# A change to a kernel

A Trainium2 kernel in Tile. Each change is traced through the code before it is run; then its result is given, and at the end why.

## The inputs

From the reference program:

~~~python
D_MODEL = 2048
BATCH = 1
SEQ = 1024
DEPTH = 1
HEAD_DIM = 64
N_Q_HEADS = D_MODEL // 128
N_KV_HEADS = 4
Q_PER_KV = N_Q_HEADS // N_KV_HEADS
ATTN_W = N_Q_HEADS * HEAD_DIM
KV_W = N_KV_HEADS * HEAD_DIM
WINDOW = 128
BLOCK = 128
SSM_W = D_MODEL // 2
GROUP = 16
N_GROUPS = SSM_W // GROUP
STATE = 64
IN_SIZES = (ATTN_W, KV_W, KV_W, ATTN_W, SSM_W, SSM_W, D_MODEL, D_MODEL)
IN_W = sum(IN_SIZES)
NORM_EPS = 1e-6
kernel_name = "hybrid_swa_sink_s5_gated_merge"
_drawn_inputs = setup_inputs
def setup_inputs(seed: int = 0) -> dict:
    key = jax.random.key(seed)
    ks = jax.random.split(key, 20)
    f32 = jnp.float32
    n = jnp.arange(STATE, dtype=f32)
    x = jax.random.normal(ks[0], (BATCH, SEQ, D_MODEL), f32)
    norm_w = 1.0 + 0.02 * jax.random.normal(ks[1], (D_MODEL,), f32)
    w_in = jax.random.normal(ks[2], (D_MODEL, IN_W), f32) * D_MODEL ** -0.5
    q_norm_w = 1.0 + 0.02 * jax.random.normal(ks[3], (HEAD_DIM,), f32)
    k_norm_w = 1.0 + 0.02 * jax.random.normal(ks[4], (HEAD_DIM,), f32)
    sinks = jax.random.normal(ks[5], (N_Q_HEADS,), f32)
    w_attn_proj = jax.random.normal(ks[6], (ATTN_W, D_MODEL), f32) * ATTN_W ** -0.5
    A_re = -0.5 + 0.01 * jax.random.normal(ks[7], (N_GROUPS, STATE), f32)
    A_im = math.pi * n[None, :] + 0.01 * jax.random.normal(ks[8], (N_GROUPS, STATE), f32)
    log_dt = jax.random.uniform(ks[9], (N_GROUPS,), f32, math.log(1e-3), math.log(1e-1))
    b_scale = (2.0 * GROUP) ** -0.5
    B_re = jax.random.normal(ks[10], (N_GROUPS, STATE, GROUP), f32) * b_scale
    B_im = jax.random.normal(ks[11], (N_GROUPS, STATE, GROUP), f32) * b_scale
    c_scale = (2.0 * STATE) ** -0.5
    C_re = jax.random.normal(ks[12], (N_GROUPS, GROUP, STATE), f32) * c_scale
    C_im = jax.random.normal(ks[13], (N_GROUPS, GROUP, STATE), f32) * c_scale
    D_skip = jax.random.normal(ks[14], (N_GROUPS, GROUP), f32)
    w_glu = jax.random.normal(ks[15], (SSM_W, 2 * SSM_W), f32) * SSM_W ** -0.5
    b_glu = 0.01 * jax.random.normal(ks[16], (2 * SSM_W,), f32)
    w_ssm_proj = jax.random.normal(ks[17], (SSM_W, D_MODEL), f32) * SSM_W ** -0.5
    w_out = jax.random.normal(ks[18], (D_MODEL, D_MODEL), f32) * D_MODEL ** -0.5
    return {"x": x, "norm_w": norm_w, "w_in": w_in, "q_norm_w": q_norm_w,
            "k_norm_w": k_norm_w, "sinks": sinks, "w_attn_proj": w_attn_proj,
            "A_re": A_re, "A_im": A_im, "log_dt": log_dt, "B_re": B_re, "B_im": B_im,
            "C_re": C_re, "C_im": C_im, "D_skip": D_skip, "w_glu": w_glu,
            "b_glu": b_glu, "w_ssm_proj": w_ssm_proj, "w_out": w_out}
def setup_inputs(seed=0):
    import zlib
    import numpy as np
    out = dict(_drawn_inputs(seed))
    spreads = {}
    factors = {'norm_w': 8.0,
     'q_norm_w': 8.0,
     'k_norm_w': 8.0,
     'sinks': 120.986,
     'A_re': 64.0,
     'A_im': 64.0,
     'log_dt': 64.0,
     'B_re': 64.0,
     'B_im': 64.0,
     'C_re': 64.0,
     'C_im': 64.0,
     'b_glu': 56.206}
    for name, (base, spread) in spreads.items():
        noise = np.random.default_rng([zlib.crc32(name.encode()), seed]).standard_normal(out[name].shape)
        drawn = base * np.exp(spread * noise) if base else spread * noise
        out[name] = __import__('jax').numpy.asarray(drawn.astype(out[name].dtype))
    for name, factor in factors.items():
        out[name] = (out[name] * factor).astype(out[name].dtype)
    return out
~~~

## The kernel

This version passes the check below. Parts that the changes do not touch are left out, as marked.

~~~python
import math
from contextlib import ExitStack
import numpy as np
import concourse.bass as bass
import concourse.tile as tile
from concourse import mybir
F32 = mybir.dt.float32
F32R = mybir.dt.float32r
I32 = mybir.dt.int32
U32 = mybir.dt.uint32
AF = mybir.ActivationFunctionType
ALU = mybir.AluOpType
AX = mybir.AxisListType
PSUM = bass.MemoryType.PSUM
DRAM = bass.MemoryType.DRAM
D = 2048
T = 1024
TH = 512
KT = 16
KC = 8
NG = 64
GB = 16
NCH = 128
NEG = -1e30
MAGIC = 12582912.0
RSQ = 1597463007.0
def _build(nc, tc, I, OUT, ctx):
    V, S, G, PE = nc.vector, nc.scalar, nc.gpsimd, nc.tensor
    cp = ctx.enter_context(tc.tile_pool(name="c", bufs=1))
    wp = ctx.enter_context(tc.tile_pool(name="w", bufs=2))
    hp = ctx.enter_context(tc.tile_pool(name="h", bufs=16))
    sp = ctx.enter_context(tc.tile_pool(name="s", bufs=3))
    pm = ctx.enter_context(tc.tile_pool(name="pm", bufs=3, space=PSUM))
    dp = ctx.enter_context(tc.tile_pool(name="d", bufs=1, space=DRAM))
# ... lines 35 to 43 stand in the diff
    def const(name, shape, pool=cp):
        t = pool.tile(list(shape), F32, name="c_" + name, bufs=1)
        nc.gpsimd.dma_start(t, I[name])
        return t
    nw = cp.tile([128, KT], F32, name="nw")
    nc.scalar.dma_start(nw, I["nw"])
    def load_const_r(name, shape):
        raw = sp.tile(list(shape), F32, tag="ev", name="cr_" + name)
        nc.gpsimd.dma_start(raw, I[name])
        t = atp.tile(list(shape), F32R, name="c_" + name, bufs=1)
        V.tensor_copy(t, raw)
        return t
    rstd = [cp.tile([128, TH], F32, name=f"rstd{h}") for h in range(2)]
    def split(src, hi, lo, src2=None):
        S.copy(hi, src)
        V.tensor_tensor(lo, src if src2 is None else src2, hi.bitcast(F32), op=ALU.subtract)
    def rsqrt(y, s, t):
        yi = y.bitcast(I32)
        V.tensor_scalar(yi, s.bitcast(I32), 1, None, op0=ALU.logical_shift_right)
        V.tensor_scalar(yi, yi, -1.0, RSQ, op0=ALU.mult, op1=ALU.add)
        for _ in range(3):
            V.tensor_tensor(t, y, y, op=ALU.mult)
            V.scalar_tensor_tensor(t, t, -0.5, s, op0=ALU.mult, op1=ALU.mult)
            V.scalar_tensor_tensor(y, t, 1.5, y, op0=ALU.add, op1=ALU.mult)
    def load_x(kt, h, tag="x", q=None):
        t = sp.tile([128, TH], F32, tag=tag, bufs=2 if tag == "x" else 3, name="x")
        (q or nc.sync).dma_start(t, I["xT"][kt, :, h * TH:(h + 1) * TH])
        return t
    def load_w(src, parts=1, hi=None, lo=None):
        raw = wp.tile([128, KC, 128], F32, tag="raw", name="wraw")
        if hi is None:
            hi = wp.tile([128, KC, 128], F32R, tag="whi", name="whi")
            lo = wp.tile([128, KC, 128], F32R, tag="wlo", name="wlo")
        for i in range(parts):
            k = slice(i * KC // parts, (i + 1) * KC // parts)
            nc.sync.dma_start(raw[:, k], src[:, k])
            split(raw[:, k], hi[:, k], lo[:, k])
        return hi, lo
    def proj(srcs, rh, rl, done=None):
        if done is not None:
            return done
        ps = pm.tile([128, TH], F32, tag="m", name="ps")
        last = len(srcs) * KC - 1
        for ci, src in enumerate(srcs):
            with tc.high_priority():
                hi, lo = load_w(src)
            for kk in range(KC):
                kt = ci * KC + kk
                PE.matmul(ps, hi[:, kk, :], rh[kt], start=(kt == 0), stop=False)
                PE.matmul(ps, hi[:, kk, :], rl[kt], start=False, stop=False)
            for kk in range(KC):
                kt = ci * KC + kk
                PE.matmul(ps, lo[:, kk, :], rh[kt], start=False, stop=(kt == last))
            yield
        return ps
    def win(n):
        return [I["w_in"][n, :, c * KC:(c + 1) * KC, :] for c in range(2)]
    def hT_tiles():
        return ([hp.tile([128, TH], F32R, tag="hh", name="hh") for _ in range(KT)],
                [hp.tile([128, TH], F32R, tag="hl", name="hl") for _ in range(KT)])
    def build_raw(h):
        hh, hl = [], []
        for kt in range(KT):
            x = load_x(kt, h, tag="ld" if kt % 2 else "x")
            a = hp.tile([128, TH], F32R, tag="hh", name="hh")
            b = hp.tile([128, TH], F32R, tag="hl", name="hl")
            S.activation(a, x, AF.Identity, scale=nw[:, kt:kt + 1])
            V.scalar_tensor_tensor(b, x, nw[:, kt:kt + 1], a.bitcast(F32), op0=ALU.mult, op1=ALU.subtract)
            hh.append(a)
            hl.append(b)
        return hh, hl
    def build_h(h):
        hh, hl = [], []
        for kt in range(KT):
            x = load_x(kt, h, tag="ld" if kt % 2 else "x")
            a = hp.tile([128, TH], F32R, tag="hh", name="hh")
            b = hp.tile([128, TH], F32R, tag="hl", name="hl")
            t = sp.tile([128, TH], F32, tag="ev", name="hn")
            V.scalar_tensor_tensor(t, x, nw[:, kt:kt + 1], rstd[h], op0=ALU.mult, op1=ALU.mult)
            split(t, a, b)
            hh.append(a)
            hl.append(b)
        return hh, hl
    def stats_close(h, acc, ps):
        PE.matmul(ps, onesD, acc, start=True, stop=True)
        s = sp.tile([128, TH], F32, tag="ev", name="ms")
        V.tensor_scalar(s, ps, 1e-6, None, op0=ALU.add)
        t = sp.tile([128, TH], F32, tag="ev", name="nt")
        rsqrt(rstd[h], s, t)
    def sigmoids(n0, dst, hh, hl, scale, a, b):
        for n in range(a, b):
            ps = yield from proj(win(n0 + n), hh, hl)
            sg = sp.tile([128, TH], F32, tag="ev", name="sg")
            V.tensor_tensor(sg, ps, scale, op=ALU.mult)
            S.activation(sg, sg, AF.Sigmoid)
            nc.gpsimd.dma_start(dst[n], sg)
    def gate(n0, dst, hh, hl, scale, by=None):
        for n in range(8):
            ps = yield from proj(win(n0 + n), hh, hl)
            sg = sp.tile([128, TH], F32, tag="ev", name="sg")
            x = sp.tile([128, TH], F32, tag="ev", name="gx")
            V.tensor_tensor(x, ps, scale, op=ALU.mult)
            S.activation(sg, x, AF.Sigmoid)
            V.tensor_tensor(sg, x, sg, op=ALU.mult)
            if by is not None:
                o = sp.tile([128, TH], F32, tag="ld", name="go")
                nc.sync.dma_start(o, by[n])
                V.tensor_tensor(sg, sg, o, op=ALU.mult)
            nc.gpsimd.dma_start(dst[n], sg)
    def uproj(h, hh, hl, done=(), early=0):
        for n in range(8):
            ps = yield from proj(win(12 + n), hh, hl, done[n] if n < len(done) else None)
            if n < early:
                raw = b0.tile([128, TH], F32, tag="x0", bufs=10, name="ur")
                S.copy(raw, ps)
                ps = raw
            ut = sp.tile([128, 8, 64], F32, tag="ev", name="ut")
            src = ps.rearrange("p (c j) -> p j c", j=8)
            V.tensor_tensor(ut, src, rstd[h].rearrange("p (c j) -> p j c", j=8), op=ALU.mult)
            nc.gpsimd.dma_start(UD[n, :, :, 64 * h:64 * h + 64].rearrange("j p c -> p j c"), ut)
    b0 = tc.alloc_tile_pool(name="b0", bufs=1)
# ... lines 165 to 180 left out
        a = hp.tile([128, TH], F32R, tag="hh", name="hh")
        b = hp.tile([128, TH], F32R, tag="hl", name="hl")
        S.activation(a, x, AF.Identity, scale=nw[:, kt:kt + 1])
# ... lines 184 to 187 left out
    def first(kt, n):
        hi, lo = w[n, kt // KC]
# ... lines 190 to 205 left out
    bg = const("bg", (128, 16))
    ps = p0.tile([128, TH], F32, tag="st", bufs=2, name="ps_st")
# ... lines 208 to 215 left out
                sq = sp.tile([128, TH], F32, tag="ev", name="sq")
# ... lines 217 to 219 left out
        ps = p0.tile([128, TH], F32, tag="st", bufs=2, name="ps_st")
        stats_close(1, acc, ps)
    KH, KL, VT, QS, RQ = [None] * 2, [None] * 2, [None] * 2, {}, {}
    def evac(ps, out, h):
        V.tensor_tensor(out, ps, rstd[h], op=ALU.mult)
    def squares(xn):
        sq = atp.tile([128, TH], F32, tag="wk", bufs=4, name="qsq")
        S.activation(sq, xn, AF.Square)
        a = atp.tile([128, TH], F32R, tag="wk", bufs=4, name="sqh")
        b = atp.tile([128, TH], F32R, tag="wk", bufs=4, name="sql")
        split(sq, a, b)
        return a, b
    def kvq(h, hh, hl):
        KH[h] = atp.tile([128, 4, TH], F32R, tag="kh", name="kh")
        KL[h] = atp.tile([128, 2, TH], F32R, tag="kl", name="kl")
        VT[h] = atp.tile([128, 4, 4, 128], F32R, tag="vt", name="vt")
        for p in range(2):
            ps = yield from proj(win(p), hh, hl)
# ... lines 238 to 240 left out
            pk = pa.tile([128, TH], F32, tag="aux", name="pk")
            PE.matmul(pk, blk, a, start=True, stop=False)
            PE.matmul(pk, blk, b, start=False, stop=True)
            s = sp.tile([128, TH], F32, tag="ev", name="ks")
            V.tensor_scalar(s, pk, 1e-6, None, op0=ALU.add)
            y = sp.tile([128, TH], F32, tag="ev", name="ky")
            t = sp.tile([128, TH], F32, tag="ev", name="kt")
            rsqrt(y, s, t)
            kk = atp.tile([128, TH], F32, tag="wk", bufs=4, name="kk")
            V.tensor_tensor(kk, kn, y, op=ALU.mult)
            V.tensor_scalar(kk, kk, kw[:, 0:1], None, op0=ALU.mult)
            e, o = KH[h][:, 2 * p, :], KH[h][:, 2 * p + 1, :]
            S.copy(e[0:64], kk[0:64])
            S.copy(e[64:128], kk[0:64])
            S.copy(o[64:128], kk[64:128])
            S.copy(o[0:64], kk[64:128])
            V.tensor_tensor(KL[h][0:64, p, :], kk[0:64], e[0:64].bitcast(F32), op=ALU.subtract)
            V.tensor_tensor(KL[h][64:128, p, :], kk[64:128], o[64:128].bitcast(F32), op=ALU.subtract)
        for p in range(2):
            ps = yield from proj(win(2 + p), hh, hl)
            vn = atp.tile([128, TH], F32, tag="wk", bufs=4, name="vn")
            evac(ps, vn, h)
            pv = pa.tile([128, 4, 128], F32, tag="aux", name="pvt")
            for b in range(4):
                PE.transpose(pv[:, b, :], vn[:, b * 128:(b + 1) * 128], ident)
            pv4 = pv.rearrange("t b (k d) -> t b k d", k=2)
            split(pv4, VT[h][:, :, 2 * p:2 * p + 2, 0:64], VT[h][:, :, 2 * p:2 * p + 2, 64:128])
        for p in range(2):
            for r in range(4):
                ps = yield from proj(win(4 + 4 * p + r), hh, hl)
# ... lines 271 to 273 left out
                if r == 0:
                    pq = pa.tile([128, TH], F32, tag="aux", name="pq")
                c0 = 128 - 2 * r
                PE.matmul(pq, sel[:, c0:c0 + 128], a, start=(r == 0), stop=False)
                PE.matmul(pq, sel[:, c0:c0 + 128], b, start=False, stop=(r == 3))
                e = atp.tile([128, TH], F32R, tag="qs", bufs=10, name="qe")
                o = atp.tile([128, TH], F32R, tag="qs", bufs=10, name="qo")
                S.activation(e[0:64], qn[0:64], AF.Identity, scale=w8[0:64, 0:1])
                S.activation(o[64:128], qn[64:128], AF.Identity, scale=w8[64:128, 0:1])
                V.scalar_tensor_tensor(e[64:128], qn[0:64], w8[0:64, 0:1], e[0:64].bitcast(F32),
                                       op0=ALU.mult, op1=ALU.subtract)
                V.scalar_tensor_tensor(o[0:64], qn[64:128], w8[64:128, 0:1], o[64:128].bitcast(F32),
                                       op0=ALU.mult, op1=ALU.subtract)
                QS[h, p, r, 0], QS[h, p, r, 1] = e, o
            sq = atp.tile([8, TH], F32, tag="rqs", bufs=1, name="rqs")
            S.copy(sq, pq[0:8])
            pt = pa.tile([128, 4, 128], F32, tag="aux", name="prq")
            for b in range(4):
                PE.transpose(pt[:, b, 0:8], sq[:, b * 128:(b + 1) * 128], ident[0:8, 0:8])
            s = atp.tile([128, 4, 8], F32, tag="rs", bufs=2, name="rs")
            V.tensor_scalar(s, pt[:, :, 0:8], 1e-6, None, op0=ALU.add)
            y = atp.tile([128, 4, 8], F32, tag="rq", bufs=4, name="rq")
            t = atp.tile([128, 4, 8], F32, tag="rt", bufs=2, name="rt")
            rsqrt(y, s, t)
            RQ[h, p] = y
    def attention(h):
        for p in range(2):
            for b in range(4):
                ao = atp.tile([128, 4, 128], F32, tag="ao", name="ao")
                for e in range(2):
                    yield from attention_block(h, p, b, e, ao)
                nc.gpsimd.dma_start(
                    AOD[h][4 * p:4 * p + 4, :, b * 128:(b + 1) * 128].rearrange("r c t -> c r t"), ao)
    def attention_block(h, p, b, e, ao):
        kv = 2 * p + e
        prev = (h, b - 1) if b else (h - 1, 3)
# ... lines 310 to 327 stand in the diff
        else:
            S.copy(sc, psc[:, :, 0:128])
        V.copy_predicated(sc, maskq.unsqueeze(1).to_broadcast([128, 4, 128]), psc[:, :, 128:256])
        m4 = atp.tile([128, 4], F32, tag="m4", name="m4")
        V.reduce_max(m4, sc, axis=AX.X)
        rq = RQ[h, p].rearrange("t b (r e) -> t b e r", e=2)[:, b, e, :]
        V.scalar_tensor_tensor(m4, m4, -1.0, rq, op0=ALU.mult, op1=ALU.mult)
        V.tensor_tensor(m4, m4, nsk[:, 4 * kv:4 * kv + 4], op=ALU.min)
        yield
        den = atp.tile([128, 4], F32, tag="den", name="den")
        es = atp.tile([128, 4], F32, tag="es", name="es")
        V.tensor_tensor(es, m4, sk[:, 4 * kv:4 * kv + 4], op=ALU.add)
        for r in range(4):
            S.activation(sc[:, r, :], sc[:, r, :], AF.Exp, bias=m4[:, r:r + 1],
                         scale=RQ[h, p][:, b, 2 * r + e:2 * r + e + 1], accum_out=den[:, r:r + 1])
        S.activation(es, es, AF.Exp)
        V.tensor_tensor(den, den, es, op=ALU.add)
        V.reciprocal(den, den)
        V.tensor_tensor(sc, sc, den.unsqueeze(2).to_broadcast([128, 4, 128]), op=ALU.mult)
        yield
        pt = pa.tile([128, 4, 128], F32, tag="pt", name="pt")
        for r in range(4):
            PE.transpose(pt[:, r, :], sc[:, r, :], ident)
        ph = atp.tile([128, 4, 128], F32R, tag="ph", bufs=1, name="ph")
        pl = atp.tile([128, 4, 128], F32R, tag="pl", bufs=1, name="pl")
        split(pt, ph, pl)
        parts = []
        for m, (hv, bv) in ((mct, (h, b)), (mpt, prev)):
# ... lines 356 to 358 left out
            a = atp.tile([128, 4, 128], F32R, tag="pa", bufs=2, name="pa")
            G.tensor_tensor(a, ph.bitcast(F32), mb, op=ALU.mult)
            c = atp.tile([128, 4, 128], F32R, tag="pb", bufs=2, name="pb")
            G.tensor_tensor(c, pl.bitcast(F32), mb, op=ALU.mult)
            parts.append((VT[hv][:, bv, kv, :], a, c))
        yield
        po = pa.tile([128, TH], F32, tag="pv", name="po")
        for n, (v, a, c) in enumerate(parts):
            PE.matmul(po, v, a, start=(n == 0), stop=False)
        for n, (v, a, c) in enumerate(parts):
            PE.matmul(po, v, c, start=False, stop=(n == len(parts) - 1))
        ol = atp.tile([64, TH], F32, tag="ol", bufs=1, name="ol")
        S.copy(ol, po[64:128])
        V.tensor_tensor(ao[z:z + 64], po[0:64].rearrange("d (r t) -> d r t", r=4),
                        ol.rearrange("d (r t) -> d r t", r=4), op=ALU.add)
        yield
    def ctable(bp, tt, eng, p1, p2, g0, ng):
        shp = [128, ng, 9, 16]
        ct = bp.tile([128, 8, 9, 16], F32, tag="ct", bufs=2, name="ct")
        u = bp.tile([128, 8, 9, 16], F32, tag="ctu", bufs=1, name="ctu")
        c1 = bp.tile([128, ng, 16], F32, tag="c1", bufs=2, name="c1")
        c2 = bp.tile([128, ng, 16], F32, tag="c2", bufs=2, name="c2")
        nc.sync.dma_start(c1, I["sC1"][:, g0:g0 + ng, :])
        nc.sync.dma_start(c2, I["sC2"][:, g0:g0 + ng, :])
        cb = lambda c: c.unsqueeze(2).to_broadcast(shp)
        pb = lambda q: q.rearrange("p k g -> p g k")[:, g0:g0 + ng, :].unsqueeze(3).to_broadcast(shp)
        tt(ct, cb(c1), pb(p1), ALU.mult, eng)
        tt(u, cb(c2), pb(p2), ALU.mult, eng)
        tt(ct, ct, u, ALU.add, eng)
        return ct
    def ssm_prep(bp, pp):
        def tl(shape, tag, bufs=1, dt=F32, name=None):
            return bp.tile(list(shape), dt, tag=tag, bufs=bufs, name=name or tag)
        def tt(o, a, b, op, eng=None):
            (eng or V).tensor_tensor(o, a, b, op=op)
        def ts(o, a, s1, s2=None, op0=ALU.mult, op1=ALU.add):
            if s2 is None:
# ... lines 396 to 400 left out
        mul, add, sub = ALU.mult, ALU.add, ALU.subtract
        N = 128
        tmp = tl((128, 16, N), "tmp")
        ar, ai, ld, t0, t1, t2, t3, dt, mag, th, sn, cs, z, cr, ci = (tmp[:, n, :] for n in range(15))
        for t, n in ((ar, "sAr"), (ai, "sAi"), (ld, "sLd")):
            nc.gpsimd.dma_start(t, I[n])
        b1, b2 = tl((128, NG, 16), "s1", name="b1"), tl((128, NG, 16), "ct", 2, name="b2")
        for t, n in ((b1, "sB1"), (b2, "sB2")):
            nc.gpsimd.dma_start(t, I[n])
# ... lines 410 to 463 left out
        V.tensor_scalar(k1, ti, 1, None, op0=ALU.bitwise_and)
# ... lines 465 to 467 left out
        V.tensor_scalar(k2, ti, 2, None, op0=ALU.bitwise_and)
# ... lines 469 to 471 left out
        V.tensor_scalar(ti, ti, 1, None, op0=ALU.add)
        V.tensor_scalar(k2, ti, 2, None, op0=ALU.bitwise_and)
# ... lines 474 to 476 left out
        pr, pi = tl((128, 9, N), "pr"), tl((128, 9, N), "pi")
# ... lines 478 to 528 left out
        al, be = tl((128, 9, NG), "al"), tl((128, 9, NG), "be")
# ... lines 530 to 547 left out
        for bt in range(4):
            ks = tl((16, GB, 8, 16), "ks")
            for q in range(GB // 8):
                g0 = bt * GB + q * 8
                ct = ctable(bp, tt, V, p1, p2, g0, 8)
                for qq in range(2):
                    pk = pp.tile([128, 4, 128], F32, tag="pa", bufs=2, name="pk")
# ... lines 555 to 564 left out
    def ssm(bp, pp):
        def tl(shape, tag, bufs=1, dt=F32, name=None):
            return bp.tile(list(shape), dt, tag=tag, bufs=bufs, name=name or tag)
# ... lines 568 to 576 left out
        mul, add, sub = ALU.mult, ALU.add, ALU.subtract
        p1, p2, al, be = (tl((128, 9, NG), n) for n in ("p1", "p2", "al", "be"))
        for n, t in enumerate((p1, p2, al, be)):
            nc.sync.dma_start(t, PTD[n])
        for bt in range(4):
            gs = bt * GB
            uq = tl((128, GB, NCH), "uq", 2)
# ... lines 584 to 586 left out
            X = tl((128, GB, NCH + 1), "X", 2)
            V.memset(X[:, :, 0:1], 0.0)
            for q in range(2):
                g0 = gs + q * 8
                w = [tl((128, 8, 64), n, 1) for n in ("pwr", "pwi", "bre", "bim")]
                for n in range(2):
                    for j in range(8):
                        nc.sync.dma_start(w[n][16 * j:16 * j + 16],
                                          PWD[n, 7 - j, g0:g0 + 8, :].unsqueeze(0).to_broadcast([16, 8, 64]))
                for n, nm in ((2, "sBrT"), (3, "sBiT")):
                    nc.sync.dma_start(w[n], I[nm][:, g0:g0 + 8, :])
                bm = tl((128, 8, 2, 64), "bm", 1)
                u = tl((128, 8, 64), "bmu", 1)
                tt(bm[:, :, 0, :], w[0], w[2], mul, G)
                tt(u, w[1], w[3], mul, G)
                tt(bm[:, :, 0, :], bm[:, :, 0, :], u, sub, G)
                tt(bm[:, :, 1, :], w[0], w[3], mul, G)
                tt(u, w[1], w[2], mul, G)
                tt(bm[:, :, 1, :], bm[:, :, 1, :], u, add, G)
                for qq in range(2):
                    px = pp.tile([128, 4, 128], F32, tag="pa", bufs=2, name="px")
                    for g in range(4):
                        gg = qq * 4 + g
                        PE.matmul(px[:, g, :], bm[:, gg, :, :].rearrange("p a b -> p (a b)"),
                                  uq[:, q * 8 + gg, :], start=True, stop=True)
                    S.copy(X[:, q * 8 + qq * 4:q * 8 + qq * 4 + 4, 1:NCH + 1], px)
                yield
            X4 = X[:, :, 1:NCH + 1].rearrange("p g (s k) -> p g s k", k=8)
# ... lines 615 to 627 left out
            for k in range(1, 8):
                bc = lambda x: x[:, 1, gs:gs + GB].unsqueeze(2).to_broadcast([128, GB, 16])
                step(X4[:, :, :, k], X4[:, :, :, k - 1], bc(al), bc(be), (GB, 16))
                yield
            for s in range(1, 16):
                step(X4[:, :, s, 7], X4[:, :, s - 1, 7], al[:, 8, gs:gs + GB], be[:, 8, gs:gs + GB], (GB,))
                if s % 4 == 3:
                    yield
            for q in range(2):
                shp = [128, 8, 15, 7]
                gl = slice(q * 8, q * 8 + 8)
                bc = lambda x: x.rearrange("p k g -> p g k")[:, gs + q * 8:gs + q * 8 + 8, 1:8] \
                    .unsqueeze(2).to_broadcast(shp)
                step(X4[:, gl, 1:16, 0:7], X4[:, gl, 0:15, 7:8].to_broadcast(shp), bc(al), bc(be), shp[1:])
                yield
            tz = tl((128, GB, 128), "tz", 1)
            for j in range(8):
                nc.sync.dma_start(tz[16 * j:16 * j + 16], KD[:, gs:gs + GB, 128 - 16 * j:256 - 16 * j])
            for q in range(2):
                ct = ctable(bp, tt, G, p1, p2, gs + q * 8, 8)
                yt = tl((128, 8, NCH), "yt", 1)
                for qq in range(2):
                    py = pp.tile([128, 4, 128], F32, tag="pb", bufs=2, name="py")
                    for g in range(4):
                        gg = q * 8 + qq * 4 + g
                        PE.matmul(py[:, g, :], tz[:, gg, :], uq[:, gg, :], start=True, stop=False)
                        PE.matmul(py[:, g, :],
                                  ct[:, qq * 4 + g, 1:9, :].rearrange("p k h -> p (k h)"),
                                  X[:, gg, 0:NCH], start=False, stop=True)
# ... lines 657 to 742 stand in the diff
            s[1] += s[2]
            while s[1] >= 1:
                s[1] -= 1
                if next(s[0], sides) is sides:
                    sides.remove(s)
                    break
    def spawn(gen, rate):
        sides.append([gen, 0.0, rate])
    def drain():
        for s in list(sides):
            for _ in s[0]:
                pass
        sides.clear()
    def drive(gen):
        while True:
            try:
                next(gen)
            except StopIteration as e:
                return e.value
            pull()
    spawn(stats1(), 1.0)
    spawn(ssm_prep(b0, p0), 1.0)
    drive(uproj(0, hh0, hl0, done, 4))
    drive(gate(20, ZD[0], hh0, hl0, rstd[0]))
    drain()
    p0.release()
    b0.release()
    atp = tc.alloc_tile_pool(name="at", bufs=2)
    pa = tc.alloc_tile_pool(name="pa", bufs=1, space=PSUM)
# ... lines 772 to 774 left out
    nc.gpsimd.dma_start(maskq, I["maskq"])
    qw = const("qw", (128, 1), atp)
    kw = const("kw", (128, 1), atp)
    sk = const("sk", (128, 16), atp)
    blk = load_const_r("blk", (128, 128))
    sel = load_const_r("sel", (128, 256))
    w8 = atp.tile([128, 1], F32, name="w8", bufs=1)
    V.tensor_scalar(w8, qw, 0.125, None, op0=ALU.mult)
    nsk = atp.tile([128, 16], F32, name="nsk", bufs=1)
    V.tensor_scalar(nsk, sk, -1.0, None, op0=ALU.mult)
    drive(kvq(0, hh0, hl0))
    spawn(attention(0), 2.2)
    hh, hl = build_raw(1)
    drive(uproj(1, hh, hl))
    drive(kvq(1, hh, hl))
# ... lines 790 to 819 stand in the diff
    f = np.float32
    off = np.cumsum([0, 1024, 256, 256, 1024, 1024, 1024, 2048, 2048])
    ar = np.arange
    heads = [4 * (2 * p + e) + r for p in range(2) for r in range(4) for e in range(2)]
    hc = np.concatenate([ar(64 * h, 64 * h + 64) for h in heads])
    uc = ar(1024).reshape(8, 8, 16).transpose(0, 2, 1).reshape(-1)
    cols = np.concatenate([off[1] + ar(256), off[2] + ar(256), off[0] + hc, off[4] + uc,
                           off[5] + ar(1024), off[3] + hc, off[6] + ar(2048), off[7] + ar(2048)])
    def tiles(w):
        k, n = w.shape
        return cc(w.reshape(k // 128, 128, n // 128, 128).transpose(2, 1, 0, 3))
    o = {}
    o["xT"] = cc(A["x"][0].T).reshape(KT, 128, T)
    o["w_in"] = tiles(A["w_in"][:, cols])
    o["w_attn"] = tiles(A["w_attn_proj"][hc])
    o["w_glu"] = tiles(A["w_glu"])
    o["w_ssm"] = tiles(A["w_ssm_proj"])
    o["w_out"] = tiles(A["w_out"])
# ... lines 838 to 841 left out
    o["bg"] = cc(A["b_glu"].reshape(16, 128).T)
# ... lines 843 to 863 left out
def _program(shapes):
    import concourse.bacc as bacc
    nc = bacc.Bacc("TRN2", target_bir_lowering=False, num_devices=1)
    I = {n: nc.dram_tensor(n, s, mybir.dt.from_np(d), kind="ExternalInput").ap() for n, (s, d) in shapes.items()}
    out = nc.dram_tensor("out", (KT, 128, T), F32, kind="ExternalOutput").ap()
    with tile.TileContext(nc, schedule_with_timeline_sim=True) as tc, ExitStack() as ctx:
        _build(nc, tc, I, out, ctx)
    nc.compile()
    return nc
def kernel(**inputs):
    from concourse.bass_utils import run_bass_kernel_spmd
# ... lines 875 to 879 left out
~~~

## The check

Each version is built for the chip and then run in the instruction-level simulator with its race detector on. The run must end, and the outputs must be finite and agree with the reference within bounds. A version can fail by a data race, a semaphore race, a deadlock, NaN or inf, wrong values, a read of memory that it has not written, or a refusal by the build. The simulator fills memory that was never written with NaN and refuses most reads of bytes that still belong to an earlier tile. Tile gives a tile its slot at its first write; tiles of one tag take their slots in the order in which the code first writes them, while other ready work may be reordered; a deadlock over slots is found when the kernel is built.

## Change 1, to the kernel above

~~~diff
--- before.py
+++ after.py
@@ -35,9 +35,15 @@
     AOD = [dp.tile([8, 128, TH], F32, name=f"aod{h}") for h in range(2)]
     AGD = [dp.tile([8, 128, TH], F32, name=f"agd{h}") for h in range(2)]
     ZD = [dp.tile([8, 128, TH], F32, name=f"zd{h}") for h in range(2)]
-    GD = dp.tile([16, 128, TH], F32, name="gd")
+    GD = [dp.tile([16, 128, TH], F32, name=f"gd{h}") for h in range(2)]
+    GSD = [dp.tile([16, 128, TH], F32, name=f"gsd{h}") for h in range(2)]
+    PD = [dp.tile([16, 128, TH], F32, name=f"pd{h}") for h in range(2)]
+    SD = [dp.tile([8, 128, TH], F32, name=f"sd{h}") for h in range(2)]
+    MD = [dp.tile([16, 128, TH], F32, name=f"md{h}") for h in range(2)]
+    CBD = {n: dp.tile([4, k, 128, TH], F32, name="cb" + n) for n, k in (("y", 4), ("a", 4), ("s", 4), ("m", 8))}
+    QD = [dp.tile([8, 128, TH], F32, name=f"qd{n}") for n in range(3)]
     UD = dp.tile([8, 8, 128, NCH], F32, name="ud")
-    YD = dp.tile([NG * 16, 8, NCH], F32, name="yd")
+    YD = dp.tile([2, NG * 16, 8, 64], F32, name="yd")
     PWD = dp.tile([2, 8, NG, 64], F32, name="pwd")
     PTD = dp.tile([4, 128, 9, NG], F32, name="ptd")
     KD = dp.tile([16, NG, 256], F32, name="kd")
@@ -310,18 +316,18 @@
         first = prev[0] < 0
         psc = pa.tile([128, 4, 256], F32, tag="sc", name="psc")
         z = 64 * e
+        spans = [(slice(0, 256), h, slice((b - 1) * 128, (b + 1) * 128))] if b else [(slice(128, 256), h, slice(0, 128))]
+        if not b and not first:
+            spans.append((slice(0, 128), prev[0], slice(384, 512)))
+        qb = [QS[h, p, r, e][:, b * 128:(b + 1) * 128] for r in range(4)]
         for r in range(4):
-            q = QS[h, p, r, e]
-            qb = q[:, b * 128:(b + 1) * 128]
-            if b:
-                spans = [(psc[:, r, :], h, slice((b - 1) * 128, (b + 1) * 128))]
-            else:
-                spans = [(psc[:, r, 128:256], h, slice(0, 128))]
-                if not first:
-                    spans.append((psc[:, r, 0:128], prev[0], slice(384, 512)))
-            for out, hk, ks in spans:
-                PE.matmul(out, qb, KH[hk][:, kv, ks], start=True, stop=False)
-                PE.matmul(out, qb[z:z + 64], KL[hk][z:z + 64, p, ks], start=False, stop=True)
+            for n, (cs, hk, ks) in enumerate(spans):
+                PE.matmul(psc[:, r, cs], qb[r], KH[hk][:, kv, ks], start=(r % 2 == 0 and n == 0), stop=False,
+                          skip_group_check=True)
+        for r in range(4):
+            for n, (cs, hk, ks) in enumerate(spans):
+                PE.matmul(psc[:, r, cs], qb[r][z:z + 64], KL[hk][z:z + 64, p, ks], start=False,
+                          stop=(r % 2 == 1 and n == len(spans) - 1), skip_group_check=True)
         sc = atp.tile([128, 4, 128], F32, tag="scs", name="scs")
         if first:
             V.memset(sc, NEG)
@@ -657,86 +663,278 @@
                     S.activation(yt[:, qq * 4:qq * 4 + 4, :], py, AF.Gelu_apprx_tanh)
                 g0 = gs + q * 8
                 for i in range(8):
-                    nc.sync.dma_start(YD[g0 * 16:(g0 + 8) * 16, i, :].rearrange("(g h) c -> h g c", h=16),
-                                      yt[16 * i:16 * i + 16])
+                    for s in range(2):
+                        nc.sync.dma_start(YD[s, g0 * 16:(g0 + 8) * 16, i, :].rearrange("(g h) c -> h g c", h=16),
+                                          yt[16 * i:16 * i + 16, :, 64 * s:64 * s + 64])
                 yield
-    def g2(name):
-        return gp.tile([128, TH], F32R, tag="g", name=name)
-    def a_tile(h, n, ah, al):
-        o = sp.tile([128, TH], F32, tag="ld", name="ao")
-        nc.sync.dma_start(o, AGD[h][n])
-        if h:
-            w = sp.tile([128, TH], F32, tag="ld", name="ag")
-            nc.sync.dma_start(w, AOD[h][n])
-            V.tensor_tensor(o, o, w, op=ALU.mult)
-        a, b = g2("ah"), g2("al")
-        split(o, a, b)
-        ah.append(a)
-        al.append(b)
-    def y_tile(h, n, yh, yl):
-        y = sp.tile([128, 8, 64], F32, tag="ld", name="y")
-        nc.sync.dma_start(y, YD[n * 128:(n + 1) * 128, :, 64 * h:64 * h + 64])
-        a, b = g2("yh"), g2("yl")
-        S.copy(a.rearrange("p (c i) -> p i c", i=8), y)
-        V.tensor_tensor(b.rearrange("p (c i) -> p i c", i=8), y,
-                        a.bitcast(F32).rearrange("p (c i) -> p i c", i=8), op=ALU.subtract)
-        yh.append(a)
-        yl.append(b)
-    def tail(h, gp, hh, hl, ah, al):
-        part, yh, yl = [], [], []
-        for n in range(16):
-            if h:
-                ps = yield from proj(win(36 + n), hh, hl)
-                sg = sp.tile([128, TH], F32, tag="ev", name="sga")
-                S.activation(sg, ps, AF.Sigmoid)
+    ADD, SUB, MUL = ALU.add, ALU.subtract, ALU.mult
+    IN_G = {4: (1, 6, 2), 8: (1, 5, 4)}
+    def unit(q, nk):
+        p, t = (gp, "g") if q in IN_G[nk] else (hp, "h")
+        return tuple(p.tile([128, TH], F32R, tag=t + x, name=f"q{q}{x}") for x in "hl")
+    def load_ops(ops, src, nk, order):
+        for q in order:
+            ops[q] = []
+            for k in range(nk):
+                t = sp.tile([128, TH], F32, tag="ld", name="op")
+                nc.sync.dma_start(t, src(q, k))
+                a, b = unit(q, nk)
+                split(t, a, b)
+                ops[q].append((a, b))
+                if k % 2:
+                    yield
+    def sums(b11, b12, b21, b22, dst, k, tile):
+        d1, t2, d7, d4 = (tile(n) for n in ("d1", "t2", "d7", "d4"))
+        G.tensor_tensor(d1, b11, b12, op=SUB)
+        G.tensor_tensor(t2, d1, b22, op=ADD)
+        V.tensor_tensor(d7, b12, b22, op=SUB)
+        V.tensor_tensor(d4, b21, t2, op=SUB)
+        for n, t in enumerate((d1, t2, d7, d4)):
+            nc.sync.dma_start(dst[n, k], t)
+    def combos(B, dst, nk):
+        ct = lambda n: cbp.tile([128, TH], F32, tag="cb", bufs=5, name="cb_" + n)
+        for k in range(nk):
+            b = [ct("b") for _ in range(4)]
+            for n, t in enumerate(b):
+                nc.sync.dma_start(t, B(n // 2, n % 2, k))
+            b11, b12, b21, b22 = b
+            d7 = ct("d7")
+            V.tensor_tensor(d7, b12, b22, op=SUB)
+            G.tensor_tensor(b12, b11, b12, op=SUB)
+            G.tensor_tensor(b22, b12, b22, op=ADD)
+            V.tensor_tensor(b21, b21, b22, op=SUB)
+            for n, t in enumerate((b12, b22, d7, b21)):
+                nc.sync.dma_start(dst[n, k], t)
+            yield
+    def source(B, dst):
+        at = {1: (0, 0), 2: (1, 0), 3: (1, 1)}
+        cn = {5: 0, 6: 1, 7: 2, 4: 3}
+        return lambda q, k: B(*at[q], k) if q in at else dst[cn[q], k]
+    ring = [0, 0]
+    def wring():
+        ring[0] += 1
+        p = cbp if ring[0] % 3 == 0 else wp
+        return [p.tile([128, KC, 128], F32R, tag=t, bufs=1 if p is cbp else 2, name=t) for t in ("whi", "wlo")]
+    def rring(src):
+        ring[1] += 1
+        p = cbp if ring[1] % 2 == 0 else wp
+        t = p.tile([128, KC, 128], F32, tag="raw", bufs=2, name="wraw")
+        nc.sync.dma_start(t, src)
+        return t
+    def wsum():
+        return cbp.tile([128, KC, 128], F32, tag="ws", bufs=2, name="ws")
+    def wsplit(src, n=KC):
+        hi, lo = wring()
+        split(src, hi[:, 0:n], lo[:, 0:n])
+        return hi, lo
+    def wadd(o, a, b):
+        G.tensor_tensor(o, a, b, op=ADD)
+    def product(ps, w, c0, rhs, first=True, last=True):
+        hi, lo = w
+        n = len(rhs)
+        for k, (rh, rl) in enumerate(rhs):
+            PE.matmul(ps, hi[:, c0 + k, :], rh, start=(first and k == 0), stop=False, skip_group_check=True)
+            PE.matmul(ps, hi[:, c0 + k, :], rl, start=False, stop=False, skip_group_check=True)
+        for k, (rh, rl) in enumerate(rhs):
+            PE.matmul(ps, lo[:, c0 + k, :], rh, start=False, stop=(last and k == n - 1), skip_group_check=True)
+    def bank(n):
+        p, t = ((pm, "m"), (p3, "n"))[n]
+        return p.tile([128, TH], F32, tag=t, name="ps" + t)
+    def pt(name):
+        return cbp.tile([128, TH], F32, tag="pr", bufs=5, name=name)
+    def et(name):
+        return sp.tile([128, TH], F32, tag="ev", name=name)
+    def ld(src, name):
+        t = sp.tile([128, TH], F32, tag="ld", name=name)
+        nc.sync.dma_start(t, src)
+        return t
+    def four(w, na, nb, ops, use):
+        with tc.high_priority():
+            ra, rb = rring(w[na]), rring(w[nb])
+            w1, w2 = wsum(), wsum()
+            t1 = wsplit(ra)
+        x = bank(0)
+        product(x, t1, 0, ops[1])
+        a = pt("qa")
+        S.copy(a, x)
+        yield
+        with tc.high_priority():
+            wadd(w1[:, 4:8], rb[:, 0:4], rb[:, 4:8])
+            wadd(w1[:, 0:4], ra[:, 0:4], w1[:, 4:8])
+            t2 = wsplit(w1)
+        y = bank(1)
+        product(y, t2, 0, ops[6])
+        b = pt("qb")
+        V.tensor_tensor(b, a, y, op=SUB)
+        yield
+        product(x, t1, 4, ops[2], first=False)
+        use("11", x, None, None)
+        yield
+        y = bank(1)
+        product(y, t2, 4, ops[5])
+        e = pt("qe")
+        V.tensor_tensor(e, y, b, op=ADD)
+        yield
+        with tc.high_priority():
+            wadd(w2[:, 0:4], ra[:, 0:4], rb[:, 0:4])
+            wadd(w2[:, 4:8], ra[:, 4:8], w1[:, 0:4])
+            t3 = wsplit(w2)
+        z = bank(0)
+        product(z, t3, 0, ops[7])
+        use("22", z, SUB, e)
+        yield
+        y = bank(1)
+        product(y, t3, 4, ops[3])
+        use("12", y, ADD, e)
+        yield
+        with tc.high_priority():
+            t4 = wsplit(rb[:, 4:8], 4)
+        product(z, t4, 0, ops[4], first=False)
+        use("21", z, SUB, b)
+        yield
+    def glu(j, ops):
+        got = {}
+        def use(at, ps, op, other):
+            h = int(at[1]) - 1
+            if at[0] == "2":
+                t = pt("sgb")
+                V.tensor_tensor(t, ps, other, op=op)
+                S.activation(t, t, AF.Sigmoid, bias=bg[:, 8 + j:9 + j])
             else:
-                sg = sp.tile([128, TH], F32, tag="x", bufs=2, name="sga")
-                nc.sync.dma_start(sg, GD[n])
-            ps = yield from proj([I["w_attn"][n]], ah, al)
-            t = gp.tile([128, TH], F32, tag="g", name="part")
-            V.tensor_tensor(t, ps, sg, op=ALU.mult)
-            part.append(t)
-            if n >= 8:
-                y_tile(h, n - 8, yh, yl)
-        sh, sl = [], []
-        for n in range(8):
-            ps = yield from proj([I["w_glu"][8 + n]], yh, yl)
-            sg = sp.tile([128, TH], F32, tag="ev", name="sgb")
-            S.activation(sg, ps, AF.Sigmoid, bias=bg[:, 8 + n:9 + n])
-            ps = yield from proj([I["w_glu"][n]], yh, yl)
-            V.scalar_tensor_tensor(sg, ps, bg[:, n:n + 1], sg, op0=ALU.add, op1=ALU.mult)
-            z = sp.tile([128, TH], F32, tag="ld", name="z")
-            nc.sync.dma_start(z, ZD[h][n])
-            V.tensor_tensor(sg, sg, z, op=ALU.mult)
-            a, b = g2("sh"), g2("sl")
-            split(sg, a, b)
-            sh.append(a)
-            sl.append(b)
-        mh, ml = [], []
-        for n in range(16):
-            ps = yield from proj(win(52 + n), hh, hl)
-            sg = sp.tile([128, TH], F32, tag="ev", name="sgs")
-            if h:
-                S.activation(sg, ps, AF.Sigmoid)
+                t = pt("ga")
+                if op is None:
+                    S.activation(t, ps, AF.Identity, bias=bg[:, j:j + 1])
+                else:
+                    V.scalar_tensor_tensor(t, ps, bg[:, j:j + 1], other, op0=ADD, op1=op)
+            got[at] = t
+            if len(got) >= 2 and ("1" + at[1]) in got and ("2" + at[1]) in got:
+                g, s = got["1" + at[1]], got["2" + at[1]]
+                z = ld(ZD[h][j], "z")
+                V.tensor_tensor(g, g, s, op=MUL)
+                o = et("s")
+                G.tensor_tensor(o.rearrange("p (c i) -> p i c", i=8), g.rearrange("p (i c) -> p i c", i=8),
+                                z.rearrange("p (c i) -> p i c", i=8), op=MUL)
+                nc.sync.dma_start(SD[h][j], o)
+        yield from four(I["w_glu"], j, 8 + j, ops, use)
+    def att_out(j, ops):
+        def use(at, ps, op, other):
+            h, n = int(at[1]) - 1, j + 8 * (int(at[0]) - 1)
+            g = ld(GD[h][n], "sga")
+            if op is not None:
+                t = et("ya")
+                V.tensor_tensor(t, ps, other, op=op)
+                G.tensor_tensor(t, t, g, op=MUL)
             else:
-                V.tensor_tensor(sg, ps, rstd[0], op=ALU.mult)
-                S.activation(sg, sg, AF.Sigmoid)
-            ps = yield from proj([I["w_ssm"][n]], sh, sl)
-            V.tensor_tensor(sg, ps, sg, op=ALU.mult)
-            V.tensor_tensor(sg, sg, part[n], op=ALU.add)
-            a, b = g2("mh"), g2("ml")
-            split(sg, a, b)
-            mh.append(a)
-            ml.append(b)
-        return mh, ml
-    def outp(h, mh, ml, ahead=None):
-        for n in range(16):
-            if ahead and 4 <= n < 12:
-                a_tile(1, n - 4, *ahead)
-            ps = yield from proj([I["w_out"][n, :, c * KC:(c + 1) * KC, :] for c in range(2)], mh, ml)
-            x = load_x(n, h, tag="ld")
-            V.tensor_tensor(x, ps, x, op=ALU.add)
-            nc.sync.dma_start(OUT[n, :, h * TH:(h + 1) * TH], x)
+                t = et("ya")
+                V.tensor_tensor(t, ps, g, op=MUL)
+            nc.sync.dma_start(PD[h][n], t)
+        yield from four(I["w_attn"], j, 8 + j, ops, use)
+    def ssm_out(j, ops):
+        got = {}
+        def use(at, ps, op, other):
+            h, n = int(at[1]) - 1, j + 8 * (int(at[0]) - 1)
+            g = ld(GSD[h][n], "sgs")
+            t = gp.tile([128, TH], F32, tag="mt", bufs=5, name="mt")
+            if op is not None:
+                V.tensor_tensor(t, ps, other, op=op)
+                V.tensor_tensor(t, t, g, op=MUL)
+            else:
+                V.tensor_tensor(t, ps, g, op=MUL)
+            p = ld(PD[h][n], "pa")
+            G.tensor_tensor(t, t, p, op=ADD)
+            got[at] = t
+            if at != "12":
+                nc.sync.dma_start(MD[h][n], t)
+            if len(got) == 4:
+                d7 = gp.tile([128, TH], F32, tag="mt", bufs=5, name="d7")
+                m11, m12, m21, m22 = (got[k] for k in ("11", "12", "21", "22"))
+                V.tensor_tensor(d7, m12, m22, op=SUB)
+                G.tensor_tensor(m12, m11, m12, op=SUB)
+                G.tensor_tensor(m22, m12, m22, op=ADD)
+                V.tensor_tensor(m21, m21, m22, op=SUB)
+                for i, v in enumerate((m12, m22, d7, m21)):
+                    nc.sync.dma_start(CBD["m"][i, j], v)
+        yield from four(I["w_ssm"], j, 8 + j, ops, use)
+    def wout(n, c):
+        return I["w_out"][n, :, c * KC:(c + 1) * KC, :]
+    def finish_out(ps, op, other, n, h):
+        x = ld(I["xT"][n, :, h * TH:(h + 1) * TH], "x")
+        if op is not None:
+            t = et("o")
+            V.tensor_tensor(t, ps, other, op=op)
+            G.tensor_tensor(x, t, x, op=ADD)
+        else:
+            V.tensor_tensor(x, ps, x, op=ADD)
+        nc.sync.dma_start(OUT[n, :, h * TH:(h + 1) * TH], x)
+    def out1(ops):
+        for i in range(0, 8, 2):
+            xs, w2 = [], []
+            for j in (i, i + 1):
+                with tc.high_priority():
+                    t = wsplit(rring(wout(j, 0)))
+                x = bank(0)
+                product(x, t, 0, ops[1])
+                a = pt("qa")
+                S.copy(a, x)
+                nc.sync.dma_start(QD[0][j], a)
+                xs.append(x)
+                yield
+            for j, x in zip((i, i + 1), xs):
+                with tc.high_priority():
+                    t = wsplit(rring(wout(j, 1)))
+                product(x, t, 0, ops[2], first=False)
+                finish_out(x, None, None, j, 0)
+                yield
+    def out2(ops):
+        for j in range(8):
+            a = ld(QD[0][j], "qa")
+            with tc.high_priority():
+                r1, r2, r3 = rring(wout(8 + j, 0)), rring(wout(8 + j, 1)), rring(wout(j, 0))
+                w1, w2 = wsum(), wsum()
+                wadd(w1, r1, r2)
+                wadd(w2, r3, w1)
+                t = wsplit(w2)
+            y = bank(1)
+            product(y, t, 0, ops[6])
+            b = pt("qb")
+            V.tensor_tensor(b, a, y, op=SUB)
+            nc.sync.dma_start(QD[1][j], b)
+            yield
+            with tc.high_priority():
+                t = wsplit(w1)
+            y = bank(1)
+            product(y, t, 0, ops[5])
+            e = pt("qe")
+            V.tensor_tensor(e, y, b, op=ADD)
+            nc.sync.dma_start(QD[2][j], e)
+            yield
+    def out3(ops):
+        for j in range(8):
+            e = ld(QD[2][j], "qe")
+            with tc.high_priority():
+                r1, r2 = rring(wout(j, 0)), rring(wout(8 + j, 0))
+                w1, w2 = wsum(), wsum()
+                wadd(w1, r1, r2)
+                r3, r4 = rring(wout(8 + j, 1)), rring(wout(j, 1))
+                t = wsplit(w1)
+            z = bank(0)
+            product(z, t, 0, ops[7])
+            finish_out(z, SUB, e, 8 + j, 1)
+            yield
+            with tc.high_priority():
+                wadd(w2, r3, r4)
+                wadd(w2, w2, w1)
+                t = wsplit(w2)
+            y = bank(1)
+            product(y, t, 0, ops[3])
+            finish_out(y, ADD, e, j, 1)
+            yield
+            with tc.high_priority():
+                t = wsplit(r3)
+            b = ld(QD[1][j], "qb")
+            product(z, t, 0, ops[4], first=False)
+            finish_out(z, SUB, b, 8 + j, 0)
+            yield
     sides = []
     def pull():
         for s in list(sides):
@@ -790,30 +988,58 @@
     drain()
     spawn(attention(1), 2.2)
     drive(gate(20, ZD[1], hh, hl, rstd[1]))
-    drive(gate(28, AGD[1], hh, hl, rstd[1]))
+    drive(sigmoids(36, GD[1], hh, hl, rstd[1], 0, 8))
     drain()
     pa.release()
     atp.release()
-    hh, hl = build_raw(0)
     bp = tc.alloc_tile_pool(name="b", bufs=1)
     pp = tc.alloc_tile_pool(name="pp", bufs=1, space=PSUM)
-    spawn(ssm(bp, pp), 1.8)
+    spawn(ssm(bp, pp), 0.8)
+    drive(sigmoids(36, GD[1], hh, hl, rstd[1], 8, 16))
+    drive(gate(28, AGD[1], hh, hl, rstd[1], AOD[1]))
+    drive(sigmoids(52, GSD[1], hh, hl, rstd[1], 0, 16))
+    hh, hl = build_raw(0)
     drive(gate(28, AGD[0], hh, hl, rstd[0], AOD[0]))
-    drive(sigmoids(36, GD, hh, hl, rstd[0], 0, 12))
+    drive(sigmoids(36, GD[0], hh, hl, rstd[0], 0, 16))
     drain()
     pp.release()
     bp.release()
-    gp = ctx.enter_context(tc.tile_pool(name="g", bufs=49))
-    ah, al = [], []
-    for n in range(8):
-        a_tile(0, n, ah, al)
-    drive(sigmoids(36, GD, hh, hl, rstd[0], 12, 16))
-    mh, ml = drive(tail(0, gp, hh, hl, ah, al))
-    hh, hl = build_h(1)
-    ah, al = [], []
-    drive(outp(0, mh, ml, (ah, al)))
-    mh, ml = drive(tail(1, gp, hh, hl, ah, al))
-    drive(outp(1, mh, ml))
+    cbp = ctx.enter_context(tc.tile_pool(name="cb", bufs=1))
+    gp = ctx.enter_context(tc.tile_pool(name="g", bufs=12))
+    p3 = ctx.enter_context(tc.tile_pool(name="p3", bufs=5, space=PSUM))
+    By = lambda i, h, k: YD[h, (4 * i + k) * 128:(4 * i + k + 1) * 128].rearrange("p i c -> p (i c)")
+    Ba = lambda i, h, k: AGD[h][4 * i + k]
+    Bs = lambda i, h, k: SD[h][4 * i + k]
+    Bm = lambda i, h, k: MD[h][8 * i + k]
+    ORDER = (1, 6, 2, 5, 7, 3, 4)
+    oy, oa, os_, om = {}, {}, {}, {}
+    spawn(combos(By, CBD["y"], 4), 0.5)
+    drive(sigmoids(52, GSD[0], hh, hl, rstd[0], 0, 8))
+    drain()
+    spawn(load_ops(oy, source(By, CBD["y"]), 4, ORDER), 0.5)
+    spawn(combos(Ba, CBD["a"], 4), 0.3)
+    drive(sigmoids(52, GSD[0], hh, hl, rstd[0], 8, 16))
+    drain()
+    def stage(f, ops, nxt=None):
+        for j in range(8):
+            if j == 7 and nxt is not None:
+                spawn(nxt, 2.0)
+            drive(f(j, ops))
+    stage(glu, oy, load_ops(oa, source(Ba, CBD["a"]), 4, ORDER))
+    drain()
+    spawn(combos(Bs, CBD["s"], 4), 0.2)
+    stage(att_out, oa, load_ops(os_, source(Bs, CBD["s"]), 4, ORDER))
+    drain()
+    sm = source(Bm, CBD["m"])
+    stage(ssm_out, os_, load_ops(om, sm, 8, (1, 2)))
+    drain()
+    spawn(load_ops(om, sm, 8, (6, 5)), 0.5)
+    drive(out1(om))
+    drain()
+    spawn(load_ops(om, sm, 8, (7, 3, 4)), 0.8)
+    drive(out2(om))
+    drain()
+    drive(out3(om))
 def _layout(inputs):
     A = {k: np.asarray(v) for k, v in inputs.items()}
     cc = np.ascontiguousarray
~~~

### Trace

1. The diff by hunk.
- DRAM tiles: `GD` becomes a pair. `GSD`, `PD`, `SD`, `MD`, `CBD` and `QD` are new. `YD` becomes `[2, 1024, 8, 64]`.
- `attention_block`: all high products come before the low ones, with one start per two `r` values in `psc`.
- `ssm`: stores to `YD` are split by `s`.
- `tail` and `outp` give way to a seven-product scheme (`four`, `out1` to `out3`) with operand loaders, sums and weight rings.
- Driver: sigmoids are computed up front. New pools are `cbp` and `p3` (5 banks); `gp` now has 12 slots per tag, 5 for `mt`.

2. Do the fewer starts in `psc` lose sums? `[128, 4, 256]` fp32 is 4096 B, two banks, with r=0,1 in one and r=2,3 in the other. The start at r=0, n=0 clears the first bank's bits, and r=1 finds clear bits and overwrites. The low products then add. At b=0, h=1 the second span also lands on clear bits. At b=0, h=0 columns 0:128 are unwritten, and the `first` branch uses a memset. The Trainium skill's PSUM page describes exactly this idiom: only the first matmul in the bank starts, and the columns are disjoint. Closed.

3. Does the algebra hold? P1=A11B11, P6=(A11+A21+A22)(B11-B12+B22), P5=(A21+A22)(B11-B12), P7=(A11+A21)(B12-B22), b=P1-P6, e=P5+b.
- C22=P7-e expands to A21B12+A22B22.
- C12=(A11+A12+A21+A22)B22+e gives A11B12+A12B22.
- C21=P7+A22(B21-B11+B12-B22)-b gives A21B11+A22B21.

The map `cn` (5→d1, 6→t2, 7→d7, 4→d4) matches the store order in `combos` and in `ssm_out`. `out1` to `out3` use the same four weight blocks. Closed.

4. Is the token order in `glu` right? `By` yields columns (i c). `use` multiplies `g` as `(i c)` by `z` as `(c i)` and writes `o` as `(c i)`. `YD[s]` receives chunks 64s to 64s+63, which is the token half. It closes.

5. GpSimd operands: `wadd`, `sums`, `combos` and every `use` give G only SBUF tiles, and V and S read the banks. The G memory rule is met.

6. PSUM in the tail: `pm` has 3 banks and `p3` has 5, so 8, with `p0`, `pa` and `pp` released. It fits exactly.

7. SBUF in the tail, per partition, in bytes. A `[128, TH]` fp32 tile is 2048; a `[128, KC, 128]` tile is 4096.
- `hp`: hh and hl, 2×16×2048 = 65536.
- `wp`: raw, whi, wlo, 3×2×4096 = 24576.
- `sp`: ev 3×2048, ld 3×2048, x 2×2048 = 16384.
- `cp`: the two `rstd` tiles alone are 4096.
- `cbp`: cb 5×2048 = 10240; whi and wlo with one slot each = 8192; raw 2×4096 = 8192; ws 2×4096 = 8192; pr 5×2048 = 10240. Sum 45056.
- `gp`: gh and gl, 2×12×2048 = 49152; mt 5×2048 = 10240. Sum 59392.

Total: 65536+24576+16384+4096+45056+59392 = 215040, before `nw`, `bg` and `ident`.

8. What is the limit? The Trainium skill's SBUF page gives 224 KiB active less 16 KiB for DMA descriptors, about 208 KiB, which is about 212,800 bytes. The sum is about 2,200 over, and the constants add more. Test against the passing code: its `gp` was 49×2048 = 100352, so its tail was 65536+24576+16384+4096+100352 = 210944, which is about 1,900 under the limit. The new `cbp` plus `gp` is 104448, growth of 4096, which crosses it. Could something have been freed? `cp`, `wp`, `hp` and `sp` are entered before and stay open: `wring` uses `wp`, `unit` uses `hp`, `ld` uses `sp`. Only `atp`, `bp` and `b0` are released. The overrun stands on the printed lines.

9. Slots, had it fitted. In `glu`, `pr` holds at most b, ga11, e, sgb22 and ga12, which is 5. In `ssm_out`, `mt` holds 4 plus `d7`, also 5. In `four`, at most two wp weight pairs are live. These close.

10. Does `out2` progress under `load_ops(om, sm, 8, (7, 3, 4))` at rate 0.8? For nk=8, operands 2, 6, 7 and 3 live in `hp`, 8 tiles each. Operand 7 takes operand 2's slots, and operand 3 needs operand 6's, last read by the j=7 product. The side reaches operand 3 at about yields 7 and 8 (after j=3), so k=0,1,2 fill all three `ld` slots. Then `a = ld(QD[0][j])` at j=4 has no slot, so `b` cannot run and `y` is not freed. Products j=4, j=4, j=5, j=5, j=6 take the 5 banks of `p3`, and the j=7 product never gets one. Operand 6 is never released, which is a cycle.

11. Two faults stand. The SBUF total of the tail pools is over the usable size whatever the schedule, and is a matter of reserving pools. The slot cycle in `out2` appears only when the schedule is formed over tiles that have places. The forecast is a refusal for space, with the slot deadlock behind it should the real limit be slightly larger.

Verdict before the run: the build refuses it (chance of passing: 7 in 100).

### Result

The version was refused by the build.

~~~text
ValueError: Not enough space for pool "g" with 58 kb per partition, max_allocated=0 in MemoryType.SB. There was 55.21875 kb per partition left
  Pool allocated at kernel.py:1008
  line 1102, in kernel: nc = _program({n: (a.shape, a.dtype) for n, a in arrays.items()})
  line 1095, in _program: with tile.TileContext(nc, schedule_with_timeline_sim=True) as tc, ExitStack() as ctx:
~~~

## Trying a fix

Steps 7 and 8 found this: pool "g" asks 58 kb, 55.21875 kb is left. `mt` can share `cb`'s five slots, because `combos` is drained before `ssm_out`. Step 10's cycle needs operands 3 and 4 loaded after `out2`; operands 1 and 2 likewise must follow `ssm_out`'s last stores.

~~~diff
--- before.py
+++ after.py
@@ -835,5 +835,5 @@
             h, n = int(at[1]) - 1, j + 8 * (int(at[0]) - 1)
             g = ld(GSD[h][n], "sgs")
-            t = gp.tile([128, TH], F32, tag="mt", bufs=5, name="mt")
+            t = cbp.tile([128, TH], F32, tag="cb", bufs=5, name="mt")
             if op is not None:
                 V.tensor_tensor(t, ps, other, op=op)
@@ -847,5 +847,5 @@
                 nc.sync.dma_start(MD[h][n], t)
             if len(got) == 4:
-                d7 = gp.tile([128, TH], F32, tag="mt", bufs=5, name="d7")
+                d7 = cbp.tile([128, TH], F32, tag="cb", bufs=5, name="d7")
                 m11, m12, m21, m22 = (got[k] for k in ("11", "12", "21", "22"))
                 V.tensor_tensor(d7, m12, m22, op=SUB)
@@ -1032,11 +1032,13 @@
     drain()
     sm = source(Bm, CBD["m"])
-    stage(ssm_out, os_, load_ops(om, sm, 8, (1, 2)))
+    stage(ssm_out, os_)
+    spawn(load_ops(om, sm, 8, (1, 2)), 1.0)
     drain()
     spawn(load_ops(om, sm, 8, (6, 5)), 0.5)
     drive(out1(om))
     drain()
-    spawn(load_ops(om, sm, 8, (7, 3, 4)), 0.8)
+    spawn(load_ops(om, sm, 8, (7,)), 0.8)
     drive(out2(om))
+    spawn(load_ops(om, sm, 8, (3, 4)), 0.8)
     drain()
     drive(out3(om))
~~~

Pool "g" falls from 58 to 48 kb, inside 55.21875. `cb` holds four results and `d7`, exactly five. At rate 2.0 the old side read `MD[0][7]` and `MD[0][15]` before `use` stored them; now every store precedes its load. Operand 3 takes slots that operand 6 has left, and operand 4 takes slots that operands 1 and 5 have left. The remaining risks are a slot cycle elsewhere, left-out lines and the numerical bounds of the seven-product sums. Chance of passing: 80 in 100.

The patched version passed the check.

The run confirms that the pools now fit and that the patched version, not run on a chip, meets the check. The space fault is cured. "must follow" is too strong: only the k=7 loads of operands 1 and 2 come before their stores in the old code. "needs operands 3 and 4 loaded after" names one cure; a separate tag for the operand loads is another place to mend. The later spawns give up overlap with `ssm_out` and `out2`; neither was tested alone.

## Why change 1 failed

The deciding rule is the builder's: all open pools must fit in a partition together. It comes from the message, and the SBUF page's figure of about 208 KiB agrees with it in size. Before the change one pool with `bufs=49` served the tail and fitted; its replacements take 4096 B more while `hp`, `wp`, `sp` and `cp` stay open.

A second fault lay behind the refusal. A load from a DRAM tile gets the stored value only where the code issues the store first. In the last trip of `ssm_out`, a side at rate 2.0 has loaded operand 1 after the second yield and operand 2 after the fourth. `use("11", ...)` stores `MD[0][7]` only after the second yield, and `use("21", ...)` stores `MD[0][15]` only after the sixth. Both loads would read unwritten memory.

On a chip. The build refuses this version, so no program exists and nothing reaches a chip.

The trace in hindsight. The forecast of a refusal for space was right. Steps 7 and 8 decided it: growth of 4096 B against about 1,900 B of room before the constants. The message's shortfall of 2848 B lies about 600 B above the overrun of about 2,200 B counted there.

Step 10's cycle was never run, since the refusal came first. The patched version rules it out by loading operands 3 and 4 after `out2`.

The trace missed a fault: the loads of `MD[0][7]` and `MD[0][15]` are issued before their stores. No run showed it, and the patched version removes it by spawning that load after the last trip of `ssm_out`.

To carry over. When one large pool is replaced by several, add up every tag times its slots across all pools still open, in bytes, and compare the growth with the room the old version had. Tags whose tiles are never live together can share slots. When a loader is spawned inside the loop that produces its source, compare the trip and the yield of each load with those of the store.
